# A change to a kernel

A Trainium2 kernel in raw Bass. Each change is traced through the code before it is run; then its result is given, and at the end why.

## The inputs

From the reference program:

~~~python
D_MODEL = 1024
BATCH = 1
SEQ = 512
DEPTH = 2
HEAD_DIM = 64
RET_HEADS = 8
DIL_HEADS = 8
SB_HEADS = D_MODEL // HEAD_DIM
RET_WIDTH = RET_HEADS * HEAD_DIM
DIL_WIDTH = DIL_HEADS * HEAD_DIM
SB_WIDTH = SB_HEADS * HEAD_DIM
HYB_IN = 4 * RET_WIDTH + 3 * DIL_WIDTH
D_FF = 2816
BLOCK = 128
RET_CHUNK = 128
RET_ROPE_THETA = 10000.0
ROPE_THETA = 500000.0
ROPE_DIM = HEAD_DIM // 4
DILATED_PATTERNS = ((128, 1), (512, 4), (2048, 16))
NORM_EPS = 1e-6
GN_EPS = 1e-5
N_EVEN = (DEPTH + 1) // 2
N_ODD = DEPTH // 2
MIX_WIDTH = D_MODEL
POOL_WIDTH = D_MODEL // 2
POOL_WINDOWS = (2, 4, 8, 16)
POOL_GROUPS = len(POOL_WINDOWS)
POOL_GC = POOL_WIDTH // POOL_GROUPS
NSA_HEADS = (MIX_WIDTH - POOL_WIDTH) // HEAD_DIM
KV_GROUPS = 2
HEADS_PER_GROUP = NSA_HEADS // KV_GROUPS
N_BRANCH = 3
CMP_LEN = 32
CMP_STRIDE = 16
SEL_LEN = 64
SEL_TOPN = 16
WINDOW = 512
Q_BLOCK = 128
D_FF_2 = 4 * D_MODEL
ROPE_THETA_2 = 10000.0
EPS = 1e-6
NEG = -1e30
FORCED_SCORE = 1e4
def setup_inputs(seed=0):
    out = dict(first_inputs(seed))
    for name, value in second_inputs(seed + 1).items():
        if name != "x":
            out[name + "_2"] = value
    return out
def setup_inputs(seed=0):
    import zlib
    import numpy as np
    out = dict(_drawn_inputs(seed))
    spreads = {}
    factors = {'ffn1_norm': 3.903,
     'ffn2_norm': 5.185,
     'ret_gn': 6.666,
     'final_norm': 2.67,
     'b_mod_2': 2.736,
     'norm1_2': 6.794,
     'q_norm_2': 8.0,
     'k_norm_2': 8.0}
    for name, (base, spread) in spreads.items():
        noise = np.random.default_rng([zlib.crc32(name.encode()), seed]).standard_normal(out[name].shape)
        drawn = base * np.exp(spread * noise) if base else spread * noise
        out[name] = __import__('jax').numpy.asarray(drawn.astype(out[name].dtype))
    for name, factor in factors.items():
        out[name] = (out[name] * factor).astype(out[name].dtype)
    return out
~~~

## The kernel

This version passes the check below. Parts that the changes do not touch are left out, as marked.

~~~python
from contextlib import ExitStack
import numpy as np
import concourse.bass as bass
from concourse import mybir
P = 128
SEQ = 512
D = 1024
KC = D // P
TB = SEQ // P
HD = 64
DEPTH = 2
D_FF = 2816
D_FF_2 = 4096
RET_W = 512
SLAB = 2048
FF_CHUNKS = D_FF // P
FF2_HALF = D_FF_2 // P // 2
N_CMP, CMP_LEN, CMP_STRIDE = 31, 32, 16
# ... lines 19 to 49 left out
        self.slab = 0
        self.proj = 0
# ... lines 52 to 62 left out
        self.late_split = None
# ... lines 64 to 66 left out
        self.rope = 0
# ... lines 68 to 79 left out
        self.mid = None
        self.soon = None
# ... lines 82 to 95 left out
def hybrid_stack_kernel(nc, A, out, stop=None):
    def slab_cols(w, c0, c1):
        return ("cols", w, c0, c1)
    phases = []
# ... lines 100 to 106 left out
    for l in range(L):
        ffn(3 * l, wslice("ffn1_w_in", l), wslice("ffn1_w_out", l))
        phases.append(("norm", 3 * l + 1, None, None))
        if l % 2 == 0:
# ... lines 111 to 120 left out
            phases.append(("projT", w, [1792], 18, None))
            turn(6, 7, of=of)
            phases.append(("projV", w, [1024, 1280], 0))
            phases.append(("retention", w, [2048, 2304, 2560]))
            phases.append(("group_norm", 0))
# ... lines 126 to 136 stand in the diff
            phases.append(("projT", w, [0, 256, 1024], 8, HD ** -0.5))
            phases.append(("projV", w, [2048, 2304], 0))
            phases.append(("projT", w, [1280], 14, None))
            phases.append(("stick", 0, w, [512, 768, 2560, 2816, 1536, 1792]))
            phases.append(("stick", 1, A["sb_w_out"][0]))
# ... lines 142 to 163 left out
            phases.append(("outp", wslice("w_ff2_2", l), half * FF2_HALF, FF2_HALF // 2, ("mod", l, 5), "act"))
    if stop is not None:
# ... lines 166 to 172 stand in the diff
    with ExitStack() as ctx:
        place = [16512]
# ... lines 175 to 185 left out
        w_hi = sb("w_hi", [P, 2, SLAB], F32R)
        w_lo = sb("w_lo", [P, 2, SLAB], F32R)
        h_at = place[0]
        h_hi = sb("h_hi", [P, KC, SEQ], F32R)
        h_lo_at = place[0]
        h_lo = sb("h_lo", [P, KC, SEQ], F32R)
# ... lines 192 to 197 left out
        nbuf = sb("nbuf", [P, 2, SEQ])
        rstd = sb("rstd", [P, SEQ])
        m_in = sb("m_in", [P, 2, D])
# ... lines 201 to 208 left out
        rcol = sb("rcol", [P, TB])
        r_both = small[:, 32:32 + TB]
        scr = sb("scr", [P, 12, SEQ], F32, at=scr_at)
        p_bufs = sb("p_bufs", [P, 4, SEQ], F32, at=h_at)
        h_lo_f32 = sb("h_lo_f32", [P, 4 * SEQ], F32, at=h_lo_at)
        pT = [sb("pT_even", [P, 13 * P], F32, at=h_lo_at), scr[:, 8:12].rearrange("p a t -> p (a t)")[:, 0:13 * P]]
        hn_s = sb("hn_s", [P, 3, 16])
        hn_r = act[:, 4:6].rearrange("p a t -> p (a t)").rearrange("p (w d) -> p w d", d=HD)
        gn_r = scr[:, 0:2].rearrange("p a t -> p (a t)").rearrange("p (w d) -> p w d", d=HD)
# ... lines 218 to 226 left out
        ps = ctx.enter_context(nc.psum_tensor("ps", [P, 8, SEQ], F32))
# ... lines 228 to 235 left out
        for name in [
            "in_loaded", "first_loaded", "first_hi", "first_lo", "zeroed", "consts_loaded", "bank_done", "bcast_done", "gate_normed", "norm_chain", "x_final", "w_hi_done",
# ... lines 238 to 244 stand in the diff
            "gate_sig", "cm_w", "cm_kp", "cm_h", "cm_act", "cm_o", "cm_k", "kd_copy", "cb_s", "cb_sm",
            "cb_sub", "cb_exp", "cb_t", "cb_pt", "cb_mix", "cb_o", "cb_w", "cb_y", "nh_mm", "nh_t", "nh_v", "oq_hi", "oq_lo", "oq_mm", "oq_x", "mod_silu", "mod_mul", "mod_add", "mod_red",
            "mod_row", "mod_col", "mod_bias", "gmod_one", "gmod_done", "stored", "dve_chain", "act_chain",
# ... lines 248 to 252 left out
        X_PARTS = (0, 2, 5, KC)
        sem_mod_even, sem_mod_odd = sem("mod_loaded_even"), sem("mod_loaded_odd")
        block = ctx.enter_context(nc.Block())
        def load_slab(sp, i, e, fill):
            if not isinstance(i, int) or i >= 2:
                sp.wait_ge(s["w_lo_done"], i - 1)
            for dst, src in fill(raw[:, e % 2]):
                sp.dma_start(dst, src).then_inc(w_loaded[e % 2], 16)
# ... lines 261 to 265 left out
        def split_lo(eng, i, e):
# ... lines 267 to 269 left out
        def part_hi(eng, i, part, parts):
            if part == 0:
                eng.wait_ge(w_loaded[i % 2], i * 16 + (32 - 16 * (i % 2)))
                eng.wait_ge(s["slab_used"], i - 1)
            cols = slice(part * SLAB // parts, (part + 1) * SLAB // parts)
            ins = eng.copy(w_hi[:, i % 2, cols], raw[:, i % 2, cols])
            if part == parts - 1:
                ins.then_inc(s["w_hi_done"], 1)
        def part_lo(eng, i, part, parts):
            if part == 0:
                eng.wait_ge(s["w_hi_done"], i + 1)
            cols = slice(part * SLAB // parts, (part + 1) * SLAB // parts)
            ins = eng.tensor_tensor(w_lo[:, i % 2, cols], raw[:, i % 2, cols], w_hi[:, i % 2, cols].bitcast(F32), ALU.subtract)
            if part == parts - 1:
                ins.then_inc(s["w_lo_done"], 1)
# ... lines 285 to 294 left out
        THREE = ((0, 0), (0, 1), (1, 0))
        def proj_piece_T(pe, e, bank, piece, inc, soon=None):
# ... lines 297 to 306 left out
        def keep_warm(pe, bank, n=1):
# ... lines 308 to 377 left out
        def pe_proj(pe, c, n, kind):
# ... lines 379 to 386 left out
            def step(j, e):
# ... lines 388 to 392 left out
                if kind == "G":
                    wbuf, hbuf = (w_hi, w_lo), (h_hi, h_lo)
# ... lines 395 to 398 left out
                    mm.then_inc(s["slab_used"], 1)
# ... lines 400 to 409 left out
                wbuf, hbuf = (w_hi, w_lo), (h_hi, h_lo)
                for t in range(TB):
                    o = ps[:, bank + t // 2, (t % 2) * 256:(t % 2) * 256 + width]
                    for k in range(KC):
                        for m, (a, b) in enumerate(THREE):
                            mm = pe.matmul(o, hbuf[b][:, k, t * P:(t + 1) * P],
                                           wbuf[a][:, (s0 + e) % 2, k * 256:k * 256 + width],
                                           start=(k == 0 and m == 0), stop=(k == KC - 1 and m == 2))
# ... lines 418 to 430 stand in the diff
            c.slab += n
            c.proj += n
        def dense_T(pe, c, n):
            for _ in range(n):
                pe.wait_ge(s["w_lo_done"], c.slab + 1)
                pe.wait_ge(s["evac_act"], c.proj - 1)
                pe.wait_ge(s["evac_dve"], c.proj - 1)
                bank = 4 + 2 * (c.proj % 2)
                wbuf, hbuf = (w_hi, w_lo), (h_hi, h_lo)
                for piece in range(2):
                    for k in range(KC):
                        at = k * 256 + piece * P
                        for m, (a, b) in enumerate(THREE):
                            mm = pe.matmul(ps[:, bank + piece], wbuf[a][:, c.slab % 2, at:at + P], hbuf[b][:, k],
                                           start=(k == 0 and m == 0), stop=(k == KC - 1 and m == 2))
                            if piece == 1 and k == KC - 1 and m == 2:
                                mm.then_inc(s["slab_used"], 1)
# ... lines 448 to 450 left out
        def pe_next_half(pe, c):
            wbuf, hbuf = (w_hi, w_lo), (h_hi, h_lo)
# ... lines 453 to 482 left out
        def advance(fill, n):
            for _ in range(n):
                next(fill, None)
        def pe_out_half(pe, c, banks=(2, 3)):
            nb = len(banks)
            wbuf, hbuf = (w_hi, w_lo), (h_hi, h_lo)
            for d in range(KC):
                if d % 4 == 0:
                    pe.wait_ge(s["w_lo_done"], c.slab + 1)
# ... lines 492 to 495 left out
                for k in range(4):
                    at = k * SEQ + (d % 4) * P
                    for m, (a, b) in enumerate(THREE):
                        mm = pe.matmul(ps[:, banks[d % nb]], wbuf[a][:, c.slab % 2, at:at + P], hbuf[b][:, 4 + k],
                                       start=(k == 0 and m == 0), stop=(k == 3 and m == 2))
                        if k == 3 and m == 2:
                            mm.then_inc(s["slab_used" if d % 4 == 3 else "oq_mm"], 1)
# ... lines 503 to 508 stand in the diff
            return lo + (12 * d + 11) // per
        def pe_outp(pe, c, n, after="act"):
            s0, r0 = c.slab, c.outp
            wbuf, abuf = (w_hi, w_lo), (a_hi, a_lo)
# ... lines 513 to 519 left out
            def begin(j):
                pe.wait_ge(s["w_lo_done"], j + (s0 + 1))
# ... lines 522 to 570 left out
        def beside_proj(eng, c, n, last, step_work, split, a_split=None):
# ... lines 572 to 591 left out
        def a_split_hi(eng, c, j, e, ahead=0):
# ... lines 593 to 598 left out
        def a_split_lo(eng, c, j, e, ahead=0):
# ... lines 600 to 630 left out
        def pe_rope(pe, c, xs, rot):
            for i, (x, o) in enumerate(xs):
                n = c.rope + i
                if n >= 2:
                    pe.wait_ge(s["rope_sin"], n - 1)
                pe.matmul(o, C(rot), x, start=True, stop=True).then_inc(s["rope_rot"], 1)
            c.rope += len(xs)
        def dve_rope(eng, c, xs, cos, sin, tmp):
            for i, (x, o) in enumerate(xs):
                n, width = c.rope + i, x.shape[-1]
                deep = tmp.shape[1] == 4
                xc, xs_ = tmp[:, n % 2 if deep else 0, 0:width], tmp[:, 2 + n % 2 if deep else 1, 0:width]
                if n and not deep:
                    eng.wait_ge(s["rope_done"], n)
                eng.tensor_tensor(xc, x, C(cos, 0, width), ALU.mult).then_inc(s["rope_cos"], 1)
                eng.wait_ge(s["rope_rot"], n + 1)
                eng.tensor_tensor(xs_, o, C(sin, 0, width), ALU.mult).then_inc(s["rope_sin"], 1)
                eng.wait_ge(s["rope_cos"], n + 1)
                eng.wait_ge(s["rope_sin"], n + 1)
                eng.tensor_tensor(x, xc, xs_, ALU.add).then_inc(s["rope_done"], 1)
            c.rope += len(xs)
        def hn_width(x):
            return [(b, min(P, x.shape[-1] - b * P)) for b in range((x.shape[-1] + P - 1) // P)]
        def pe_hn_sum(pe, c, sqs, col):
            c.hnsq += len(sqs)
            pe.wait_ge(s["hn_sq"], c.hnsq)
            for j, x in enumerate(sqs):
                for b, m in hn_width(x):
                    at = col + 8 * j + 2 * b
                    mm = pe.matmul(ps[0:m, 3, at:at + 2], x[:, b * P:b * P + m], C("head_cols"), start=True, stop=True)
            mm.then_inc(s["hn_sum"], 1)
# ... lines 662 to 665 left out
        def dve_hn_factor(eng, c, m, w, col, upto=None, eps=EPS):
# ... lines 667 to 678 left out
        def pe_hn_bcast(pe, c, x, o, r, j):
            for b, m in hn_width(x):
                at = 8 * j + 2 * b
                mm = pe.transpose(o[:, b * P:b * P + m], r[0:m, at:at + 2].rearrange("p h d -> p (h d)"),
                                  C("ident")[0:m, 0:m])
            mm.then_inc(s["hn_bcast"], 1)
        def dve_hn_scale(eng, c, x, o, gain):
            c.hn += 1
            eng.wait_ge(s["hn_bcast"], c.hn)
            eng.scalar_tensor_tensor(x, x, gain, o, ALU.mult, ALU.mult).then_inc(s["hn_done"], 1)
        def qk_rows(h):
            return slice((h % 2) * HD, (h % 2) * HD + HD)
        def att_unit(spec, i):
# ... lines 692 to 698 stand in the diff
            return small[:, 8 + 8 * (ag % 2):16 + 8 * (ag % 2)]
        p_rec = small[:, 24:32].rearrange("p (i o) -> p i o", o=2)
        def rec_wide(c):
            return scr[:, 2 * (1 - c.outp % 2)].rearrange("p (i o d) -> p i o d", o=2, d=HD)
        def o_bank(ag):
# ... lines 704 to 710 stand in the diff
            for i in range(-1, n + 1):
                if i + 1 < n:
                    hp, br, I = att_unit(spec, i + 1)
                    a = c.att + i + 1
                    pe.wait_ge(s["att_max"], 2 * a)
                    for o in range(2):
                        h = 2 * hp + o
                        pe.matmul(ps[:, o, 0:(I + 1) * P], spec["q"](h)[:, I * P:(I + 1) * P],
                                  spec["k"](br, h)[:, 0:(I + 1) * P], start=True, stop=True).then_inc(s["att_s"], 1)
                if i >= 1 and i % 4 == 0:
# ... lines 721 to 723 left out
                    for I in range(TB):
                        mm = pe.transpose(ps[:, r_bank(ag), I * P:(I + 1) * P],
                                          rec_wide(c)[:, I].rearrange("p o d -> p (o d)"), C("ident"))
# ... lines 727 to 734 stand in the diff
                    hp, br, I = att_unit(spec, i - 1)
                    a, ag = c.att + i - 1, c.attg + (i - 1) // 4
                    pe.wait_ge(s["att_pt"], 2 * (a + 1))
                    if I == 3:
# ... lines 739 to 745 stand in the diff
                    I = att_unit(spec, i)[2]
                    a = c.att + i
                    pe.wait_ge(s["att_exp"], 2 * (a + 1))
                    for o in range(2):
                        for b in range(I + 1):
# ... lines 751 to 756 left out
        def act_attention(eng, c, spec, hook):
# ... lines 758 to 761 left out
            for i in range(-1, n + 1):
                if i + 1 < n:
                    I = att_unit(spec, i + 1)[2]
# ... lines 765 to 767 left out
                    for o in range(2):
                        eng.wait_ge(s["att_max"], 2 * a + o + 1)
                        p = p_buf(a, o, (I + 1) * P)
                        eng.activation(p, p, ACT.Exp, bias=p_top(a)[:, o:o + 1], scale=-1.0,
                                       accum_out=p_den(ag)[:, 2 * I + o:2 * I + o + 1]).then_inc(s["att_exp"], 1)
                if 0 <= i < n:
                    I = att_unit(spec, i)[2]
                    a = c.att + i
                    eng.wait_ge(s["att_o"], a)
# ... lines 777 to 783 stand in the diff
                if i >= 0 and i % 4 == 3:
                    ag = c.attg + i // 4
                    eng.wait_ge(s["att_r"], ag + 1)
                    eng.copy(nbuf[:, ag % 2], ps[:, r_bank(ag)]).then_inc(s["att_rc"], 1)
# ... lines 788 to 797 left out
        def dve_attention(eng, c, spec, hook, gain):
            n = 4 * len(spec["pairs"])
            n_mm = c.oq // 4 * 3
            for i in range(n + 2):
                hook(i)
                if i < n:
                    I = att_unit(spec, i)[2]
                    W = (I + 1) * P
# ... lines 806 to 860 left out
        def link(eng, ins, also=None):
# ... lines 862 to 868 left out
        def _(sp):
            c = Cursor()
            def rows(w):
                return w.rearrange("(k p) n -> p k n", p=P)
# ... lines 873 to 896 left out
            for pi, ph in enumerate(phases):
                if ph[0] == "proj":
                    kind, w, off = ph[2][0]
                    def fill(dst, j):
                        d3 = dst.rearrange("p (k n) -> p k n", n=256)
# ... lines 902 to 907 left out
                elif ph[0] == "outp":
                    w, c0, n = ph[1:4]
                    def fill(dst, j):
# ... lines 911 to 915 left out
                elif ph[0] in ("projT", "projV", "retention") or ph[:2] == ("stick", 0):
                    for col in ph[3] if ph[0] == "stick" else ph[2]:
                        def fill(dst, j):
                            d3 = dst.rearrange("p (k n) -> p k n", n=256)
                            return [(d3[:, a * 4:a * 4 + 4, :], rows(ph[2] if ph[0] == "stick" else ph[1])[:, a * 4:a * 4 + 4, col:col + 256])
# ... lines 921 to 931 stand in the diff
                    for col in (0, SEQ):
                        def fill(dst, j):
                            d3 = dst.rearrange("p (k n) -> p k n", n=SEQ)
                            return [(d3[:, a * 2:a * 2 + 2, :], rows(w_out)[:, a * 2:a * 2 + 2, col:col + SEQ])
                                    for a in range(2)]
                        load(1, fill)
                elif ph[0] == "projG":
                    def fill(dst, j):
                        d3 = dst.rearrange("p (k n) -> p k n", n=256)
# ... lines 941 to 943 left out
                elif ph[0] == "rope" and not decays_asked:
                    decays_asked = True
                    sp.wait_ge(s["x_ready"], KC * sum(q[0] == "outp" for q in phases[:pi]))
                    sp.dma_start(scr[:, 0:8], A["decays"].rearrange("h p t -> p h t")).then_inc(s["dec_loaded"], 16)
# ... lines 948 to 966 left out
        dil_spec = {
            "pairs": [(hp, 0) for hp in range(4)], "y": 16, "mask": "mask_dil", "gate": None, "fill": (8, 12), "parts": 2,
            "q": lambda h: act[qk_rows(h), DIL_AT[h // 2]],
            "k": lambda br, h: act[qk_rows(h), DIL_AT[4 + h // 2]],
            "v": lambda br, h, b: ret_v[:, b, h * HD:(h + 1) * HD],
        }
# ... lines 973 to 985 left out
        def slab_rope(c, j):
            bank = 4 + 2 * ((c.proj - 1) % 2)
            return [(act[:, 8 + j + 4 * a], ps[:, bank + a]) for a in range(2)]
# ... lines 989 to 993 left out
        rope_tmp = scr[:, 8:12]
# ... lines 995 to 1030 left out
        def evac_projection(ph, i, bank, mine):
            src = ps[:, bank + mine]
            if ph[0] == "retention":
                return act[:, 8 + i + 4 * mine], src
            if ph[0] == "projT":
                return act[:, ph[3] + 2 * i + mine], src
            src = src.rearrange("p (a n) -> p a n", a=2)
            two = slice(2 * mine, 2 * mine + 2)
            if ph[2][0] == 1536:
                return nsa_v[:, two], src
            v = ret_v if ph[2][0] in (1024, 3072, 3328) else head_v
            i += ph[3]
            return v[:, two, 256 * i:256 * i + 256], src
        STEPS = ("rope", "group_norm", "turn", "nsa_pre", "nsa")
        def beside_projection(eng, c, ph, last, split, mine, name, next_ph=None, only=None):
            for i in range(len(ph[2])) if only is None else [only]:
                eng.wait_ge(s["slab_used"], c.slab + 1)
                bank = 4 + 2 * (c.proj % 2)
                if split is None:
                    pass
                elif mine == 0 or i < len(ph[2]) - 1 or next_ph not in STEPS:
                    split(eng, c.slab + 2, c.slab)
                else:
                    c.late_split = lambda n=c.slab: split(eng, n + 2, n)
                if ph[0] == "projG":
                    if mine == 0:
                        eng.copy(gates_T, ps[0:24, bank]).then_inc(s[name], 1)
                    else:
                        eng.wait_ge(s[name], c.proj)
                        eng.sem_inc(s[name], 1)
                elif not c.deferred:
                    dst, src = evac_projection(ph, i, bank, mine)
                    (eng.copy if mine == 0 else eng.tensor_copy)(dst, src).then_inc(s[name], 1)
                elif ph[0] in ("projT", "retention") and mine == 1:
                    eng.wait_ge(s["rstd_done"], c.norm)
                    for piece in range(2):
                        dst, src = evac_projection(ph, i, bank, piece)
                        scale = ph[4] if ph[0] == "projT" and ph[4] is not None and i < 2 else 1.0
                        ins = eng.scalar_tensor_tensor(dst, src, scale, rstd[:, :], ALU.mult, ALU.mult)
                    ins.then_inc(s[name], 1)
                elif ph[0] == "projV" and mine == 0:
                    eng.wait_ge(s["rstd_done"], c.norm)
                    for b in range(TB):
                        dst, src = evac_projection(ph, i, bank, b // 2)
                        ins = eng.mul(dst[:, b % 2], src[:, b % 2], rcol[:, b:b + 1])
                    ins.then_inc(s[name], 1)
                else:
                    if c.proj:
                        eng.wait_ge(s[name], c.proj)
                    eng.sem_inc(s[name], 1)
                c.slab += 1
                c.proj += 1
# ... lines 1083 to 1086 left out
        def _(pe):
# ... lines 1088 to 1092 left out
            for ph in phases:
# ... lines 1094 to 1126 left out
                elif ph[0] == "rope":
                    pe.wait_ge(s["evac_dve"], c.proj - 1)
                    pe_rope(pe, c, rope_xs(c, ph[1]), ph[2])
                elif ph[0] == "turn":
                    def mid(xs=last_turn(c), n=c.proj):
                        pe.wait_ge(s["evac_dve"], n)
                        pe_rope(pe, c, xs, "rot_dil")
                    c.mid = mid
                elif ph[0] == "retention":
                    projected = c.proj
                    pe.wait_ge(s["rope_done"], c.rope)
                    fill = dense_T(pe, c, len(ph[2]))
                    for i in range(17):
                        if i < 16:
                            pair, J = i // 4, i % 4
                            for o in range(2):
                                if i:
                                    pe.wait_ge(s["ret_p"], 2 * i - 1 + o)
# ... lines 1145 to 1156 stand in the diff
                                pe.wait_ge(s["evac_act"], projected)
                                pe.wait_ge(s["evac_dve"], projected)
                            if J == 0 and pair >= 2:
                                pe.wait_ge(s["ret_copy"], pair - 1)
                            for o in range(2):
                                h = 2 * pair + o
                                pe.wait_ge(s["ret_p"], 2 * i - 1 + o)
                                pe.matmul(ps[qk_rows(o), pair % 2, J * P:], ret_v[:, J, h * HD:(h + 1) * HD],
                                          scr[:, 8 + 2 * ((i - 1) % 2) + o, 0:SEQ - J * P], start=(J == 0), stop=(J == 3)
                                          ).then_inc(s["ret_o"], 1)
                elif ph[0] == "group_norm":
                    step = ph[1]
                    if step == 0:
# ... lines 1170 to 1194 stand in the diff
                    q_at, k_at, v_of, _ = sb_homes(half)
                    if half == 0:
                        pe.wait_ge(s["evac_act"], c.proj - 2)
                        pe.wait_ge(s["evac_dve"], c.proj - 2)
# ... lines 1199 to 1219 left out
                    def sb_a(v):
                        u = u0 + v
                        J = sb_unit(v)[1]
# ... lines 1223 to 1274 left out
                elif ph[0] == "nsa":
# ... lines 1276 to 1294 left out
                    for g in range(2):
                        pe.wait_ge(s["cb_pt"], 2 * l + g + 1)
                        for j in range(2):
                            pe.matmul(ps[:, 4 + 2 * g + j], v_cmp[:, g, j * P:(j + 1) * P], scr[:, 4 + g],
                                      start=True, stop=True).then_inc(s["cb_mix"], 1)
# ... lines 1300 to 1306 stand in the diff
                        pe.matmul(ps[:, 2 + g % 2], pool_w[:, g], act[:, 8 + g], start=True, stop=True
                                  ).then_inc(s["pl_mm"], 1)
                    pe_attention(pe, c, nsa_spec, pool)
                elif ph[0] == "nsa_pre":
                    l, step = ph[1:]
                    h0, d0 = 2 + 4 * l, 4 + 7 * l
                    def k_turn():
                        pe.wait_ge(s["hn_done"], d0 + 7)
                        pe_rope(pe, c, [(k_compressed, ps[:, 2, 0:N_CMP])], "rot")
                    def q_late():
                        pe.wait_ge(s["hn_chain"], h0 + 3)
# ... lines 1318 to 1321 left out
                    if step == 1:
# ... lines 1323 to 1327 left out
                        fill = dense_T(pe, c, 1)
# ... lines 1329 to 1377 left out
        def _(eng):
# ... lines 1379 to 1385 left out
            for pi, ph in enumerate(phases):
# ... lines 1387 to 1468 left out
                elif ph[0] == "group_norm":
                    step = ph[1]
                    if step == 2:
                        eng.activation(act[:, 16:20], act[:, 16:20], ACT.Silu).then_inc(s["ret_gate"], 1)
                    if step in (1, 2):
                        act_hn_root(eng, c, P, 16)
                    if step in (0, 1):
                        if step == 1:
                            eng.wait_ge(s["hn_sum"], 1)
                        for i in range(2):
                            g = 2 * step + i
                            eng.wait_ge(s["ret_cen"], g + 1)
# ... lines 1481 to 1491 stand in the diff
                    act_attention(eng, c, dil_spec, hook)
                elif ph[0] == "stick":
# ... lines 1494 to 1499 left out
                    def sb_logs(v):
                        u = u0 + v
                        J = sb_unit(v)[1]
                        W = SEQ - J * P
                        if J == 3 and u >= 8:
                            eng.wait_ge(s["sb_a"], 8 * (u // 4 - 1))
                        if half and J == 3 and v == 4:
                            eng.wait_ge(s["slab_used"], s0)
                        for o in range(2):
                            eng.wait_ge(s["sb_z"], 2 * u + o + 1)
                            eng.activation(sb_sp(u, o), sb_bank(u, o)[:, 0:W], ACT.Abs).then_inc(s["sb_abs"], 1)
# ... lines 1511 to 1516 left out
                    def sb_weights(v):
                        u = u0 + v
                        W = SEQ - sb_unit(v)[1] * P
# ... lines 1520 to 1632 left out
        def _(eng):
# ... lines 1634 to 1636 left out
            for g in range(DEPTH * 6):
# ... lines 1638 to 1665 left out
                if part == 5:
# ... lines 1667 to 1671 left out
                    for half in range(2):
                        scale = mods[:, l * 48 + (3 * half + 1) * KC:l * 48 + (3 * half + 2) * KC]
                        eng.tensor_scalar(gmod[:, l, half], scale, 1.0, None, ALU.add).then_inc(s["gmod_one"], 1)
                        eng.wait_ge(s["gmod_one"], 2 * l + half + 1)
                        ins = eng.tensor_tensor(gmod[:, l, half], gmod[:, l, half],
                                                PR("norms", (7 + 2 * l + half) * KC, KC), ALU.mult)
                    ins.then_inc(s["gmod_done"], 1)
            eng.wait_ge(s["consts_loaded"], 16)
            sums = [m_in[:, 0, 0:SEQ], m_in[:, 1, 0:SEQ]]
            n_sum = n_tail = 0
            for pi, ph in enumerate(phases):
# ... lines 1683 to 1689 stand in the diff
                        eng.wait_ge(s["evac_dve"], n_proj - 1 + g // 2)
                    u = act[:, 8 + g]
# ... lines 1692 to 1706 left out
                    eng.tensor_tensor(u, mean, u, ALU.subtract).then_inc(s["pl_x"], 1)
                    eng.wait_ge(s["pl_x"], 4 * l + g + 1)
        @block.vector
        def _(eng):
# ... lines 1711 to 1722 left out
            def scale(g, bank):
                dve_hn_scale(eng, c, act[:, g], ps[:, bank], PR("ret_gn", g))
                eng.wait_ge(s["hn_done"], c.hn)
                eng.wait_ge(s["ret_gate"], 1)
                eng.tensor_tensor(act[:, g], act[:, g], act[:, 16 + g], ALU.mult).then_inc(s["ret_y"], 1)
            for pi, ph in enumerate(phases):
# ... lines 1729 to 1832 left out
                            eng.tensor_tensor(dst, st[:, 0:SEQ], st[:, SEQ:], ALU.mult).then_inc(s["evac_dve"], 1)
# ... lines 1834 to 1839 left out
                            eng.tensor_tensor(dst, st, st, ALU.mult).then_inc(s["evac_dve"], 1)
# ... lines 1841 to 1878 left out
                elif ph[0] == "rope":
                    eng.wait_ge(s["evac_dve"], c.proj)
                    dve_rope(eng, c, rope_xs(c, ph[1]), ph[3], ph[4], rope_tmp)
                elif ph[0] == "retention":
                    eng.wait_ge(s["dec_loaded"], 16)
                    def gn_copy(g):
                        eng.wait_ge(s["ret_o"], 8 * (g + 1))
                        eng.tensor_copy(act[:, g], ps[:, g % 2]).then_inc(s["ret_copy"], 1)
                    for i in range(16):
                        pair, J = i // 4, i % 4
                        W = SEQ - J * P
                        for o in range(2):
                            eng.wait_ge(s["ret_s"], 2 * i + 1 + o)
                            if i >= 2:
# ... lines 1893 to 1906 stand in the diff
                    def center(g):
                        eng.wait_ge(s["ret_mean"], g + 1)
                        eng.tensor_tensor(act[:, g], act[:, g], ps[:, g % 2], ALU.subtract).then_inc(s["ret_cen"], 1)
# ... lines 1910 to 1915 stand in the diff
                        center(3)
                        eng.wait_ge(s["ret_cen"], 4)
                    elif step == 2:
                        scale(0, 0)
                        scale(1, 1)
                        dve_hn_factor(eng, c, P, 16, 0, eps=GN_EPS)
                elif ph[0] == "turn":
                    eng.wait_ge(s["evac_dve"], c.proj)
                    dve_rope(eng, c, last_turn(c), "cos_dil", "sin_dil", rope_tmp)
# ... lines 1925 to 1940 stand in the diff
                    dve_attention(eng, c, dil_spec, hook, lambda d: 1.0)
                elif ph[0] == "stick":
# ... lines 1943 to 2095 left out
                elif ph[0] == "nsa_pre":
# ... lines 2097 to 2108 left out
                    elif step == 1:
# ... lines 2110 to 2119 left out
                        eng.wait_ge(s["hn_done"], c.hn)
# ... lines 2121 to 2132 left out
                    elif step == 4:
                        eng.wait_ge(s["hn_done"], c.hn)
                        dve_rope(eng, c, [(act[:, 14 + i], ps[:, i]) for i in range(2)], "cos", "sin", tmp)
                        dve_hn_scale(eng, c, k_compressed, ps[:, 2, 192:192 + N_CMP], PR("k_norm", 3 * l))
                        late()
                        eng.wait_ge(s["hn_done"], c.hn)
# ... lines 2139 to 2146 stand in the diff
    def put(name, value):
        at, width = CONST_COLS[name]
        t[:, at:at + width] = value
# ... lines 2150 to 2237 left out
    A = {n: nc.dram_tensor(f"in_{n}", a.shape, mybir.dt.from_np(a.dtype), kind="ExternalInput").ap()
         for n, a in arrays.items()}
# ... lines 2240 to 2243 left out
~~~

## The check

Each version is built for the chip and then run in the instruction-level simulator with its race detector on. The run must end, and the outputs must be finite and agree with the reference within bounds. A version can fail by a data race, a semaphore race, a deadlock, NaN or inf, wrong values, a read of memory that it has not written, or a refusal by the build. The simulator fills memory that was never written with NaN and refuses most reads of bytes that still belong to an earlier tile. The race detector takes semaphore waits and drains, with what follows from them, as order. Queue order serves between TensorE's matmuls and transposes, except in the row-tile case below; on another engine it does not order a compute instruction's write after an earlier compute instruction's read, whatever the distance. It also counts as data races, when nothing orders them, two engines on one PSUM bank and 32-partition quadrant, reads included; two matmuls from different row tiles of one tiling mode into one bank and quadrant; and two Pool instructions in which different Q7 cores both read or both write the same 16 partitions, the cores being counted from each operand's start partition. A wait on an engine's compute instruction covers its earlier compute instructions. Most reads of SBUF or PSUM bytes last written under another tensor's name are refused, padding included.

## Change 1, to the kernel above

~~~diff
--- before.py
+++ after.py
@@ -126,11 +126,9 @@
             phases.append(("projT", w, [2816], 20, None))
             phases.append(("group_norm", 1))
             phases.append(("turn",))
+            phases.append(("group_norm", 2))
             phases.append(("projV", w, [3072], 0))
-            phases.append(("group_norm", 2))
-            phases.append(("projV", w, [3328], 1))
-            phases.append(("group_norm", 3))
-            phases.append(("dilated", A["hyb_w_out"][0], ("one",)))
+            phases.append(("dilated", A["hyb_w_out"][0], ("projV", w, [3328], 1)))
             phases.append(("outp", A["hyb_w_out"][0], 4, 2, ("one",), "att"))
         else:
             w = A["sb_w_in"][0]
@@ -166,7 +164,7 @@
         phases = phases[:stop]
     def slabs_of(ph):
         return {"proj": lambda: len(ph[2]), "outp": lambda: ph[3], "projT": lambda: len(ph[2]),
-                "projV": lambda: len(ph[2]), "projG": lambda: 1, "nsa": lambda: 3, "dilated": lambda: 2, "stick": lambda: 6 if ph[1] == 0 else 2,
+                "projV": lambda: len(ph[2]), "projG": lambda: 1, "nsa": lambda: 3, "dilated": lambda: 3, "stick": lambda: 6 if ph[1] == 0 else 2,
                 "retention": lambda: len(ph[2])}.get(ph[0], lambda: 0)()
     N_SLABS = sum(slabs_of(ph) for ph in phases)
     last_slabs = max(i for i, ph in enumerate(phases) if slabs_of(ph))
@@ -238,7 +236,7 @@
             "w_lo_done", "slab_used", "evac_act", "evac_dve", "a_hi_done", "a_lo_done", "up_normed", "x_ready",
             "sq_done", "sums_done", "sums_copied", "ssq_done", "rms_done", "rstd_done", "h_full", "h_hi_done", "h_lo_done", "rope_cos",
             "rope_rot", "rope_sin", "rope_done", "hn_sq", "hn_sum", "hn_ms", "hn_rms", "hn_chain", "hn_bcast",
-            "hn_done", "dec_loaded", "ret_s", "ret_p", "ret_o", "ret_copy", "ret_mean", "ret_cen", "ret_gate",
+            "hn_done", "dv_half", "dec_loaded", "ret_s", "ret_p", "ret_o", "ret_copy", "ret_mean", "ret_cen", "ret_gate",
             "ret_y", "att_s", "att_max", "att_exp", "att_t", "att_pt", "att_o", "att_rec", "att_r", "att_rc", "att_w",
             "att_y", "sb_z", "sb_abs", "sb_e", "sb_ln", "sb_sp", "sb_msk", "sb_sum",
             "sb_cut", "sb_a", "sb_exp", "sb_o", "sb_y", "pl_sum", "pl_tail", "pl_x", "pl_mm", "gate_t",
@@ -418,13 +416,16 @@
                     if t == 0 and c.mid:
                         c.mid()
                         c.mid = None
+                    elif t == 1 and c.soon:
+                        c.soon()
+                        c.soon = None
                 mm.then_inc(s["slab_used"], 1)
             lo = 0
             if q0 < 2:
                 for j in range(2 - q0):
                     step(j, j)
                 lo = 2 - q0
-            elif c.soon:
+            elif c.soon and n > 1:
                 step(0, 0)
                 lo = 1
             first_then_pairs(pe, lo, n, step)
@@ -503,6 +504,25 @@
                             c.slab += d % 4 == 3
                             c.oq += 1
                         yield
+        def pe_dil_values(pe, c):
+            pe.wait_ge(s["w_lo_done"], c.slab + 1)
+            wbuf, hbuf = (w_hi, w_lo), (h_hi, h_lo)
+            for n, (ks, pair) in enumerate(((range(4, KC), 0), (range(4, KC), 1), (range(4), 0), (range(4), 1))):
+                for k in ks:
+                    for t in (2 * pair, 2 * pair + 1):
+                        for m, (a, b) in enumerate(THREE):
+                            mm = pe.matmul(ps[:, 2 + pair, (t % 2) * 256:(t % 2) * 256 + 256],
+                                           hbuf[b][:, k, t * P:(t + 1) * P],
+                                           wbuf[a][:, c.slab % 2, k * 256:k * 256 + 256],
+                                           start=(k == 4 and t % 2 == 0 and m == 0), stop=(k == 3 and m == 2),
+                                           skip_group_check=True)
+                            if k == ks[-1] and t % 2 == 1 and m == 2 and n == 1:
+                                mm.then_inc(s["dv_half"], 1)
+                            elif k == ks[-1] and t % 2 == 1 and m == 2 and n == 3:
+                                mm.then_inc(s["slab_used"], 1)
+                                c.slab += 1
+                                c.proj += 1
+                            yield
         POOL_UNITS = (0, 1, 3, 4)
         def half_unit(spec, d):
             lo, per = spec["fill"]
@@ -692,7 +712,11 @@
             hp, br = spec["pairs"][i // 4]
             return hp, br, 3 - i % 4
         def p_buf(a, o, W):
-            return p_bufs[:, 2 * (a % 2) + o, 0:W]
+            return (scr[:, 4:8] if a < 8 else p_bufs)[:, 2 * (a % 2) + o, 0:W]
+        def p_T(a, o):
+            if o == 0 and a < 8:
+                return m_in[:, :, :].rearrange("p a t -> p (a t)")[:, 0:13 * P]
+            return pT[o]
         def p_top(a):
             return small[:, 2 * (a % 4):2 * (a % 4) + 2]
         def p_den(ag):
@@ -704,7 +728,7 @@
             return 4 + ag % 2
         def r_bank(ag):
             return 5 - ag % 2
-        def pe_attention(pe, c, spec, pool=None):
+        def pe_attention(pe, c, spec, beside=None):
             n = 4 * len(spec["pairs"])
             lo, per = spec["fill"]
             fill = pe_out_half(pe, c)
@@ -727,8 +751,8 @@
                     mm.then_inc(s["att_r"], 1)
                 if i == 0:
                     wait_projections(pe, c)
-                if pool and i in POOL_UNITS:
-                    pool(POOL_UNITS.index(i))
+                if beside:
+                    beside(i)
                 if lo <= i < n:
                     advance(fill, per)
                 if i >= 1:
@@ -739,7 +763,7 @@
                         pe.wait_ge(s["att_rc"], ag)
                     for o in range(2):
                         mm = pe.matmul(ps[qk_rows(o), o_bank(ag), I * P:], spec["v"](br, 2 * hp + o, I),
-                                       pT[o][:, 4 * I * P:(3 * I + 4) * P], start=(I == 3), stop=(I == 0),
+                                       p_T(a, o)[:, 4 * I * P:(3 * I + 4) * P], start=(I == 3), stop=(I == 0),
                                        skip_group_check=True)
                     mm.then_inc(s["att_o"], 1)
                 if 0 <= i < n:
@@ -777,7 +801,7 @@
                     back = 2 if I == 3 else 0
                     for o in range(2):
                         eng.wait_ge(s["att_t"], 2 * a + o + 1)
-                        to = pT[o][:, (I - back) * P:(4 * I + 3 - back) * P].rearrange("p (b n) -> p b n", n=3 * P)
+                        to = p_T(a, o)[:, (I - back) * P:(4 * I + 3 - back) * P].rearrange("p (b n) -> p b n", n=3 * P)
                         eng.copy(to[:, :, back * P:(back + 1) * P],
                                  ps[:, 6 + o, 0:(I + 1) * P].rearrange("p (b n) -> p b n", n=P)
                                  ).then_inc(s["att_pt"], 1)
@@ -921,11 +945,11 @@
                                     for a in range(2)]
                         load(1, fill)
                 elif ph[0] in ("nsa", "dilated") or ph[:2] == ("stick", 1):
-                    if ph[0] == "nsa":
-                        col = ph[2][0]
+                    if ph[0] in ("nsa", "dilated"):
+                        w_v, col = (ph[3] if ph[0] == "nsa" else ph[2])[1], (ph[3] if ph[0] == "nsa" else ph[2])[2][0]
                         def fill(dst, j):
                             d3 = dst.rearrange("p (k n) -> p k n", n=256)
-                            return [(d3[:, a * 4:a * 4 + 4, :], rows(ph[3][1])[:, a * 4:a * 4 + 4, col:col + 256])
+                            return [(d3[:, a * 4:a * 4 + 4, :], rows(w_v)[:, a * 4:a * 4 + 4, col:col + 256])
                                     for a in range(2)]
                         load(1, fill)
                     w_out = {"nsa": lambda: ph[4], "dilated": lambda: ph[1], "stick": lambda: ph[2]}[ph[0]]()
@@ -1145,12 +1169,12 @@
                                 rows = qk_rows(o)
                                 pe.matmul(ps[:, 2 + o, 0:SEQ - J * P], act[rows, K0 + pair, J * P:(J + 1) * P],
                                           act[rows, Q0 + pair, J * P:], start=True, stop=True).then_inc(s["ret_s"], 1)
-                            if J == 3 and pair:
+                            if i in (10, 15):
                                 pe.wait_ge(s["rope_sin"], c.rope)
-                            advance(fill, 12)
-                            if J == 2 and pair:
+                            advance(fill, 9)
+                            if i in (8, 13):
                                 pe.wait_ge(s["evac_dve"], c.proj)
-                                pe_rope(pe, c, slab_rope(c, pair - 1), "rot_dil")
+                                pe_rope(pe, c, slab_rope(c, 0 if i == 8 else 1), "rot_dil")
                         if i:
                             pair, J = (i - 1) // 4, (i - 1) % 4
                             if i == 1:
@@ -1170,25 +1194,38 @@
                         pe.wait_ge(s["ret_copy"], 4)
                         for g in (0, 1):
                             pe.matmul(ps[:, g], C("bones"), act[:, g], start=True, stop=True).then_inc(s["ret_mean"], 1)
+                        def mid(xs=slab_rope(c, 2), n=c.proj):
+                            pe.wait_ge(s["evac_dve"], n)
+                            pe_rope(pe, c, xs, "rot_dil")
+                        c.mid = mid
                     elif step == 1:
+                        pe.wait_ge(s["rope_sin"], c.rope)
                         pe_hn_sum(pe, c, [nbuf[:, 0], nbuf[:, 1]], 0)
                         pe.wait_ge(s["ret_cen"], 2)
                         for g in (2, 3):
                             pe.matmul(ps[:, g - 2], C("bones"), act[:, g], start=True, stop=True).then_inc(s["ret_mean"], 1)
                     elif step == 2:
-                        pe.wait_ge(s["ret_cen"], 4)
-                        pe.wait_ge(s["hn_chain"], 1)
-                        for g in (0, 1):
-                            pe_hn_bcast(pe, c, act[:, g], ps[:, g], gn_r, g)
-                        pe_hn_sum(pe, c, [nbuf[:, 0], nbuf[:, 1]], 0)
-                    elif step == 3:
-                        pe.wait_ge(s["hn_chain"], 2)
-                        pe.wait_ge(s["hn_done"], 2)
-                        for g in (0, 1):
-                            pe_hn_bcast(pe, c, act[:, 2 + g], ps[:, 2 + g], gn_r, g)
+                        def soon():
+                            pe.wait_ge(s["ret_cen"], 4)
+                            pe.wait_ge(s["hn_chain"], 1)
+                            for g in (0, 1):
+                                pe_hn_bcast(pe, c, act[:, g], ps[:, g], gn_r, g)
+                            pe_hn_sum(pe, c, [nbuf[:, 0], nbuf[:, 1]], 0)
+                        c.soon = soon
                 elif ph[0] == "dilated":
                     pe.wait_ge(s["rope_done"], c.rope)
-                    pe_attention(pe, c, dil_spec)
+                    values, projected = pe_dil_values(pe, c), c.proj + 1
+                    def beside(i):
+                        if i in (0, 2):
+                            g = i // 2
+                            pe.wait_ge(s["hn_chain"], 2)
+                            pe.wait_ge(s["hn_done"], 2 + g)
+                            pe_hn_bcast(pe, c, act[:, 2 + g], ps[:, 5], gn_r, g)
+                        if 0 <= i < 6:
+                            advance(values, 16)
+                        elif i == 8:
+                            pe.wait_ge(s["evac_act"], projected)
+                    pe_attention(pe, c, dil_spec, beside)
                 elif ph[0] == "stick":
                     half = ph[1]
                     u0 = 16 * half
@@ -1300,7 +1337,10 @@
                     keep_warm(pe, 2, 5)
                     pe.wait_ge(s["cb_o"], 2 * (l + 1))
                     pe.wait_ge(s["cb_y"], 2 * (l + 1))
-                    def pool(g):
+                    def pool(i):
+                        if i not in POOL_UNITS:
+                            return
+                        g = POOL_UNITS.index(i)
                         pe.wait_ge(s["pl_x"], 4 * l + g + 1)
                         if g >= 2:
                             pe.wait_ge(s["oq_lo"], 8 + 4 * l + g - 1)
@@ -1481,11 +1521,24 @@
                             eng.activation(nbuf[:, i], act[:, g], ACT.Square).then_inc(s["hn_sq"], 1)
                 elif ph[0] == "dilated":
                     wait_projections(eng, c)
+                    eng.wait_ge(s["mod_row"], 16 * 5)
                     c.base = 16
+                    c.slab += 1
+                    c.proj += 1
                     def hook(i):
-                        if 2 <= i < 6:
-                            eng.wait_ge(s["ret_y"], i - 1)
-                            eng.copy(h_hi[:, 2 + i], act[:, i - 2]).then_inc(s["oq_hi"], 1)
+                        if 3 <= i < 7:
+                            if i == 3:
+                                eng.wait_ge(s["dv_half"], 1)
+                            eng.wait_ge(s["ret_y"], i - 2)
+                            eng.copy(h_hi[:, 1 + i], act[:, i - 3]).then_inc(s["oq_hi"], 1)
+                            if i == 6:
+                                eng.wait_ge(s["slab_used"], c.slab)
+                                for b in range(TB):
+                                    dst, src = evac_projection(ph[2], 0, 2, b // 2)
+                                    ins = eng.mul(dst[:, b % 2], src[:, b % 2], rcol[:, b:b + 1])
+                                ins.then_inc(s["evac_act"], 1)
+                        elif 7 <= i < 11:
+                            part_hi(eng, c.slab + 1, i - 7, 4)
                         elif i == 13:
                             eng.wait_ge(s["att_y"], c.yt + 2)
                             a_split_hi(eng, c, 0, 0)
@@ -1683,7 +1736,7 @@
                 if ph[0] != "nsa":
                     continue
                 l = ph[1]
-                n_proj = sum(1 if q[0] == "nsa" else slabs_of(q) for q in phases[:pi] if q[0] in ("proj", "projT", "projV", "projG", "nsa", "retention"))
+                n_proj = sum(1 if q[0] in ("nsa", "dilated") else slabs_of(q) for q in phases[:pi] if q[0] in ("proj", "projT", "projV", "projG", "nsa", "retention", "dilated"))
                 for g, win in enumerate(POOL_WINDOWS):
                     if g % 2 == 0:
                         eng.wait_ge(s["evac_act"], n_proj - 1 + g // 2)
@@ -1893,14 +1946,15 @@
                                 eng.wait_ge(s["ret_o"], 2 * (i - 2) + 1 + o)
                             eng.tensor_tensor(scr[:, 8 + 2 * (i % 2) + o, 0:W], ps[:, 2 + o, 0:W],
                                               scr[:, 2 * pair + o, 0:W], ALU.mult).then_inc(s["ret_p"], 1)
-                        if J == 0 and pair:
-                            beside_projection(eng, c, ph, last, split_lo, 1, "evac_dve", None, pair - 1)
+                        if i in (6, 11):
+                            beside_projection(eng, c, ph, last, split_lo, 1, "evac_dve", None, 0 if i == 6 else 1)
                         if J == 1 and pair:
                             gn_copy(pair - 1)
-                        if J == 2 and pair:
+                        if i in (8, 13):
                             eng.wait_ge(s["evac_dve"], c.proj)
-                            dve_rope(eng, c, slab_rope(c, pair - 1), "cos_dil", "sin_dil", nbuf)
+                            dve_rope(eng, c, slab_rope(c, 0 if i == 8 else 1), "cos_dil", "sin_dil", nbuf)
                     gn_copy(3)
+                    beside_projection(eng, c, ph, last, split_lo, 1, "evac_dve", None, 2)
                     eng.wait_ge(s["ret_copy"], 4)
                 elif ph[0] == "group_norm":
                     step = ph[1]
@@ -1910,6 +1964,9 @@
                     if step == 0:
                         center(0)
                         center(1)
+                        eng.wait_ge(s["evac_dve"], c.proj)
+                        dve_rope(eng, c, slab_rope(c, 2), "cos_dil", "sin_dil", rope_tmp)
+                        eng.wait_ge(s["rope_done"], c.rope)
                     elif step == 1:
                         dve_hn_factor(eng, c, P, 16, 0, eps=GN_EPS)
                         center(2)
@@ -1925,16 +1982,22 @@
                 elif ph[0] == "dilated":
                     wait_projections(eng, c)
                     c.base = 16
+                    c.slab += 1
+                    c.proj += 1
                     def hook(i):
-                        if 3 <= i < 7:
-                            part_lo(eng, c.slab + 1, i - 3, 4)
-                        if i in (1, 2):
-                            scale(1 + i, 1 + i)
-                        elif 4 <= i < 8:
-                            eng.wait_ge(s["oq_hi"], i - 3)
-                            eng.wait_ge(s["ret_y"], i - 3)
-                            eng.tensor_tensor(h_lo[:, i], act[:, i - 4], h_hi[:, i].bitcast(F32), ALU.subtract
+                        if i in (1, 3):
+                            scale(2 + i // 2, 5)
+                        elif 5 <= i < 9:
+                            eng.wait_ge(s["oq_hi"], i - 4)
+                            eng.wait_ge(s["ret_y"], i - 4)
+                            eng.tensor_tensor(h_lo[:, i - 1], act[:, i - 5], h_hi[:, i - 1].bitcast(F32), ALU.subtract
                                               ).then_inc(s["oq_lo"], 1)
+                            if i == 8:
+                                eng.wait_ge(s["slab_used"], c.slab)
+                                eng.wait_ge(s["evac_dve"], c.proj - 1)
+                                eng.sem_inc(s["evac_dve"], 1)
+                        elif 9 <= i < 13:
+                            part_lo(eng, c.slab + 1, i - 9, 4)
                         elif i == 15:
                             eng.wait_ge(s["att_y"], c.yt + 2)
                             a_split_lo(eng, c, 0, 0)
@@ -2139,8 +2202,7 @@
                         dve_rope(eng, c, [(k_compressed, ps[:, 2, 0:N_CMP])], "cos_cmp", "sin_cmp", tmp)
                         link(eng, eng.memset(p_cmp[:, :, :, N_CMP:], 0.0))
                 if c.late_split and ph[0] in STEPS and phases[pi + 1][0] not in STEPS:
-                    if phases[pi + 1][0] != "dilated":
-                        c.late_split()
+                    c.late_split()
                     c.late_split = None
 def constants():
     t = np.zeros((P, N_CONST), np.float32)
~~~

### Trace

1. The hunks in order:
 - Phases: `("group_norm", 2)` moves ahead of `projV [3072]`. `projV [3328]` becomes an argument of `dilated`. `group_norm 3` goes.
 - `slabs_of`: dilated becomes 3.
 - New semaphore `dv_half`.
 - `pe_proj`: `c.soon` is run at t == 1, and the early step needs `n > 1`.
 - `pe_dil_values`: banks 2 and 3, reads h_hi/h_lo and w slabs.
 - `p_buf` for a < 8 moves to scr[4:8]. `p_T` for o = 0, a < 8 moves to m_in.
 - `pe_attention` takes `beside`.
 - SP fill: dilated loads a value slab first.
 - Retention: rope and projection timings change. The third slab is evacuated after `gn_copy(3)` and rotated in group_norm 0.
 - PE group_norm 0, 1, 2: `mid`, a `rope_sin` wait, `soon`. PE dilated: `beside`.
 - ACT and DVE dilated hooks are shifted, with the values' evacuation added.
 - Pool `n_proj` counts dilated. The `late_split` exception goes.

2. Slab count. Before: projV 3072 (1), projV 3328 (1), dilated 2. After: projV 3072 (1), dilated 3. The total is the same, and the order (3328, then w_out columns 0 and SEQ) is the same, so slab parity holds. The nsa fill now takes its column from `ph[3][2][0]` instead of `ph[2][0]`. The nsa tuple is left out, so this is not judged.

3. Trip count of `pe_dil_values`. Each of four groups is 4 k × 2 t × 3 m = 24 matmuls, 96 in all. `advance(values, 16)` for i = 0..5 gives 96. `dv_half` fires at matmul 48, the end of i = 2. `slab_used` fires at matmul 96, at i = 5, and `c.slab += 1` runs before that yield. The counts close.

4. Accumulation flags. Bank 2 + pair: `start` is true only at k = 4, t even, m = 0. By the Trainium skill's page on PSUM that clears the whole bank's bits on the written quadrants. The odd t's first matmul without it finds clear bits in columns 256:512 and overwrites. Later k values add in both halves. The result is right.

5. Do h_hi and h_lo survive until the values are done? Chunks 4..7 are read in groups 0 and 1. ACT writes h_hi[4] at hook 3 after `wait_ge(s["dv_half"], 1)`. DVE writes h_lo[4] at hook 5 after `oq_hi` ≥ 1, which follows that wait. Chunks 0..3 share bytes with p_bufs and pT_even, which are used only from a = 8. The first DVE use at i = 8 comes after the hook waits `slab_used`, since `hook(i)` is called before the unit's work. This closes.

6. Bank 3 between `pe_hn_sum` and the values. DVE reads the sums in `dve_hn_factor`. `beside(0)` waits `hn_chain` ≥ 2 before `advance(values, 16)`. Bank 3 is ordered. Banks 2 and 3 against `pe_out_half` from i = 8: `beside(8)` waits `evac_act` ≥ projected, and ACT evacuates both banks. Ordered.

7. Bank 5 for the late broadcasts. `beside(0)` writes ps[:,5] after `wait_projections`. DVE reads it at hook 1 in `scale(2, 5)`. `beside(2)` waits `hn_done` ≥ 3, which that scale raises (1 and 2 come from group_norm 2). DVE hook 3 reads again. The next writer is the transpose to r_bank(0) = 5 at i = 4. Its wait lines are left out, but it reads `rec_wide`, written by DVE later in its own queue. No fault is shown.

8. Deadlock around the hooks. ACT hook 6 waits `ret_y` ≥ 4 (DVE hook 3, fed by the PE broadcast at i = 2) and `slab_used` from PE i = 5. PE at i = 5 needs `att_exp` of unit 5 and `att_pt` of unit 4, both issued by ACT before hook 6 on the printed loop order. No cycle is visible.

9. The removed `group_norm 3` carried two PE waits: `hn_chain` ≥ 2 and `hn_done` ≥ 2. Both stood before the whole of `dilated`. They now sit in `beside(0)`, called at i = 0. What runs earlier? `pe_attention` begins at i = -1. There i + 1 = 0, a = c.att = 0 for the first attention, and `pe.wait_ge(s["att_max"], 2 * a)` waits for 0, which is always met. Then `pe.matmul(ps[:, o, 0:(I + 1) * P], ...)` with I = 3 writes 512 columns of bank 0 and bank 1 on all partitions.

10. Who last read banks 0 and 1? DVE, in group_norm 2: `scale(0, 0)` and `scale(1, 1)`, each `scalar_tensor_tensor(x, x, gain, o, ...)` with o = ps[:, 0] and ps[:, 1]. They wait for `hn_bcast` 1 and 2, raised by `soon`, which PE now issues at t == 1 of projV 3072. Question: does anything PE waits for after `soon` follow these reads?

11. PE waits after the broadcasts, in order. Inside `soon`, `pe_hn_sum` waits `hn_sq`, raised by ACT squares that need `ret_cen`. DVE raised `ret_cen` in group_norm 1, before the scales. The rest of the projV step, t = 1..3, shows matmuls without waits, then `slab_used`. Then `dilated` waits `rope_done` ≥ c.rope. The last rope is `turn`.

12. Does `rope_done` cover the scales? DVE takes phases in the order group_norm 1, turn, group_norm 2, projV, dilated. `dve_rope(eng, c, last_turn(c), ...)` comes before `scale(0, 0)` in its queue. A wait on an engine's compute instruction covers its earlier compute instructions, not later ones, so `rope_done` says nothing of the scales. In the passing order the same held, but group_norm 3's `hn_done` ≥ 2 closed it.

13. Could another wait help? `wait_projections(pe, c)` would cover DVE's projV evacuation count, which follows the scales, but it stands under `if i == 0`, after the i = -1 matmuls. The wait of unit 1's scores, `att_max` ≥ 2, is also later. pe_proj's waits at the start of a step lie before `soon`. The left-out PE projV branch could hold a trailing wait; none is printed. So PE's first scores into banks 0 and 1 and DVE's reads of the broadcast rstd there are unordered. In time DVE may well be done first, since some dozens of matmuls lie between, but for these two instructions the detector takes only waits and drains, with what follows from them, as order. The Trainium skill's PSUM page also names PE write against VectorE read on one bank × quadrant as a collision.

14. Remaining places. m_in as pT for a < 8: ACT waits `mod_row` ≥ 80 before writing. The increments of `mod_row` and the Pool's later reads are in left-out lines, so this stays open. 13 × 128 = 1664 of 2048 columns, in range. scr[4:8] held decays read by retention on DVE, which waits `ret_copy` ≥ 4 after those reads, before it writes there in the attention units; PE's `gn_r` is scr[0:2], disjoint.

15. Splits. projV 3072 is slab s-1 and splits s+1. The hooks split c.slab + 1 = s + 2 after `slab_used` ≥ s + 1, with hi parts at 7..10 and lo parts at 9..12. `late_split` before projV runs at group_norm 2. Consistent.

16. Forecast. The values' arithmetic, flags and counts hold. The fault that printed lines show is the missing `hn_done` order at i = -1 for banks 0 and 1, present on every schedule to a detector that follows waits. It should be reported as a data race. What could overturn it is only an unseen PE wait after projV 3072.

Verdict before the run: it fails with a data race (chance of passing: 17 in 100).

### Result

The version failed with a data race.

~~~text
PsumBankConflict: PSUM bank conflict (core 0): PE WRITE(ps) and the earlier DVE READ(ps) both use PSUM bank 0, partitions 0-31, and nothing orders them: the earlier instruction is DVE instruction #276 and engine PE is only synchronized with DVE instructions through #275.
Prior Instruction I-15069 : DVE TensorScalarPtr wait:S[hn_bcast]>=1 out=[dt.float32@act_55_set:[[11264, 128], [1, 512]]] in=[dt.float32@act_55_set:[[11264, 128], [1, 512]], dt.float32@params_64_set+91:[[407, 128], [1, 1]], dt.float32@ps_set:[[4096, 128], [1, 512]]] op0=AluOpType.mult reverse0=False op1=AluOpType.mult reverse1=False apply_transpose=False is_tensor_scalar_addr=False is_scalar_tensor_tensor=True is_tensor_tensor_scan=False negate_second_output=False  update:S[hn_done]++1
Current Instruction I-2593 :  PE Matmult wait:S[att_max]>=0 out=[dt.float32@ps_set:[[4096, 128], [1, 512]]] in=[dt.float32@act_55_set+5120:[[11264, 64], [1, 512]], dt.float32@act_55_set+4480:[[11264, 64], [1, 128]]] start_tensor_calc=True stop_tensor_calc=True tile_size=(64, 128) tile_position=(0, 0)  update:S[att_s]++1
~~~

## Trying a fix

Steps 9 to 13 found this: PE I-2593 with `wait:S[att_max]>=0` is the i = -1 score matmul into bank 0, and DVE I-15069, instruction #276, is the read in `scale(0, 0)`; PE is synchronized only through #275. The repair owes `hn_done` ≥ 2 before `pe_attention`, which covers bank 1's `scale(1, 1)` too.

~~~diff
--- before.py
+++ after.py
@@ -1215,4 +1215,5 @@
                 elif ph[0] == "dilated":
                     pe.wait_ge(s["rope_done"], c.rope)
+                    pe.wait_ge(s["hn_done"], 2)
                     values, projected = pe_dil_values(pe, c), c.proj + 1
                     def beside(i):
~~~

The second `hn_done` is raised by `scale(1, 1)`, later in DVE's queue than the reported read, so both banks are covered before the first scores. Those scales need only `soon`, already issued in the projection, and `ret_gate`, so no cycle is expected. The remaining risk is a second fault that this one hid, chiefly the reuse of `m_in` behind `mod_row`, whose increments stand in left-out lines. Chance of passing: 70 in 100.

The patched version deadlocked.

~~~text
DeadlockException: Deadlock detected!
simulate(): machine quiescent with 42 timeline(s) still parked — deadlock:
  core 0 I-11078: parked on DeviceAcquire { device: Engine { engine: Activation, component: WAIT_STAGE }, role: OTHER, parts: DeviceParts { mask: 65535, mode: 0 } }
  core 0 I-11078: parked on SemWait { wait: SyncWait { sync_type: semaphore, id: 151, ant_name: Some("att_max"), wait_mode: sem_ge_imm, wait_value: Some(19), wait_reg: None }, receive_overhead_ns: 8 }
  core 0 I-11080: parked on DeviceAcquire { device: Engine { engine: Activation, component: WAIT_STAGE }, role: OTHER, parts: DeviceParts { mask: 65535, mode: 0 } }
  core 0 I-11082: parked on DeviceAcquire { device: Engine { engine: Activation, component: WAIT_STAGE }, role: OTHER, parts: DeviceParts { mask: 65535, mode: 0 } }
[cut]
~~~

### A second try, on top of the first

The first fault is gone: no conflict is reported, and the run now reaches a deadlock behind it. The message is cut after its ACT entries. ACT waits for `att_max` ≥ 19 = 2·9 + 0 + 1, the exponent of unit 9, issued at i = 8. DVE raises that only after `hook(9)`, where `part_lo` part 0 waits for the whole slab's `w_hi_done`. Change 1 spreads `part_hi` over ACT hooks 7 to 10, and only part 3, at hook 10, raises it. So DVE 9 needs ACT 10, and ACT 8 needs DVE 9; step 15 missed this. The high split must end by hook 7, which lies before the parked exponent. Delaying the low split instead likely meets the out projection's `w_lo_done` wait, due at unit 12.

~~~diff
--- before.py
+++ after.py
@@ -1539,6 +1539,6 @@
                                     ins = eng.mul(dst[:, b % 2], src[:, b % 2], rcol[:, b:b + 1])
                                 ins.then_inc(s["evac_act"], 1)
-                        elif 7 <= i < 11:
-                            part_hi(eng, c.slab + 1, i - 7, 4)
+                        elif i == 7:
+                            part_hi(eng, c.slab + 1, 0, 1)
                         elif i == 13:
                             eng.wait_ge(s["att_y"], c.yt + 2)
~~~

Hook 7 lies before the parked exponent in ACT's order, so the whole high half and its single `w_hi_done` come before DVE needs them at hook 9. Slab numbers, `slab_used` waits and increment counts stay the same. The low half still ends at hook 12, ahead of the second output slab. What remains is a fault past unit 9, where no run has yet gone, or a race on `m_in` in left-out lines. Chance of passing: 74 in 100.

The patched version passed the check.

The pass confirms both repairs in the simulator; the patched version was not run on a chip. Both faults are cured. ACT gives up the four-part spread of the high split. The wait for `hn_done` ≥ 2 in `beside(0)` is now redundant. "The high split must end by hook 7" is too strong: ending at ACT hook 8 breaks this cycle too, with low parts from DVE hook 10. The call of ACT's hook stands in left-out lines, but hook 7 comes before trip 8's exponent wherever in a trip it is called. DVE's entry is cut from the message; its wait is read from the code, and the pass bears it out.

## Why change 1 failed

In the passing kernel, PE's group_norm 3 came after the scales of group_norm 2 and held `pe.wait_ge(s["hn_done"], 2)`, which ordered both reads before dilated. The rule is the checker's and the Trainium skill's PSUM page's: two engines on one bank and quadrant need an order.

By the PSUM page, an overlap on a chip raises `PSUM_COLLISION` and can give wrong reads, and an early score would overwrite the factors. The 48 matmuls left in projV after `soon` make that less likely but guarantee nothing.

The second fault has its own rule: where a semaphore is raised only by the last part of a split, nothing that this last part needs first may stand behind a wait for it, counted through both engines' loops. ACT issues unit i + 1's exponent at i, so DVE's consumer needs a hook at least two later than ACT's last producer if that exponent precedes the hook. Before the change, ACT's dilated hook held no `part_hi`: the high split went with projV 3328, ahead of the loop, and only the low parts were in it, at DVE's hooks 3 to 6.

The trace in hindsight. Steps 9 to 13 decided the first fault. For the second, step 8 is false in "No cycle is visible": it followed ACT hook 6 but not the split hooks. Step 15's "Consistent" holds for slab numbers and counts, not for the order of the hooks: it set "hi parts at 7..10 and lo parts at 9..12" side by side without asking which part raises `w_hi_done`.

Step 11 is false in "The rest of the projV step, t = 1..3": `c.soon()` is called after the matmuls of t = 1, so only t = 2 and 3 remain, 2 × 8 × 3 = 48 matmuls. The finding stands.

Steps 2, 7, 8, 13 and 14 leaned on left-out lines. The first result settles step 13's doubt: no unseen PE wait covers the read. The patched version keeps the nsa fill, the bank 5 broadcasts and `m_in` as the change made them, so its pass answers those doubts in the simulator.

To carry over. When a removed phase carried a cross-engine wait and the wait moves into a callback of a software-pipelined loop, check whether the loop's i = -1 trip already writes the PSUM banks which that wait protected. When work is spread over such a loop's hooks, find the part that raises the semaphore and check that it can be reached while another engine's hook still waits for it.
